# Token-major sum of squares for the RMS norms, and a different split of the expert work done ahead between the top-k and gate phases

A Trainium2 kernel in raw Bass, reviewed for correctness before it was run.

## The reference

~~~python
import math
import jax, jax.numpy as jnp
from jax import lax
import numpy as np
D_MODEL = 1024
BATCH = 1
SEQ = 256
DEPTH = 2
CHUNK = 64
HEAD_DIM = 64
SSM_WIDTH = D_MODEL // 4
ATT_WIDTH = (D_MODEL - SSM_WIDTH) // 2
RET_WIDTH = D_MODEL - SSM_WIDTH - ATT_WIDTH
ATT_HEADS = ATT_WIDTH // HEAD_DIM
RET_HEADS = RET_WIDTH // HEAD_DIM
IN_COLS = 3 * ATT_WIDTH + 4 * RET_WIDTH + SSM_WIDTH
ATT_LEFT_CHUNKS = 8
ATT_BAND = (ATT_LEFT_CHUNKS + 1) * CHUNK
REL_CLIP = 256
ROPE_BASE = 10000.0
SSM_GROUP = 16
SSM_GROUPS = SSM_WIDTH // SSM_GROUP
SSM_STATE = 64
PEER_HEADS = 8
PEER_TOPK = 16
PEER_NKEYS = 128
PEER_QDIM = 256
PEER_N = PEER_NKEYS * PEER_NKEYS
PEER_BLOCK = 128
EPS = 1e-6
kernel_name = 'hybrid_streaming_encoder_block'
def _rms(x):
    xf = x.astype(jnp.float32)
    return xf * lax.rsqrt(jnp.mean(xf * xf, axis=-1, keepdims=True) + EPS)
def rms_norm(x, gain):
    return (_rms(x) * gain.astype(jnp.float32)).astype(x.dtype)
def chunk_attention(q, k, v, rel_bias):
    b, l, h, dh = q.shape
    nc = l // CHUNK
    qc = q.reshape(b, nc, CHUNK, h, dh)
    kc = k.reshape(b, nc, CHUNK, h, dh)
    vc = v.reshape(b, nc, CHUNK, h, dh)
    pad = ((0, 0), (ATT_LEFT_CHUNKS, 0), (0, 0), (0, 0), (0, 0))
    kp = jnp.pad(kc, pad)
    vp = jnp.pad(vc, pad)
    kb = jnp.concatenate([kp[:, j:j + nc] for j in range(ATT_LEFT_CHUNKS + 1)], axis=2)
    vb = jnp.concatenate([vp[:, j:j + nc] for j in range(ATT_LEFT_CHUNKS + 1)], axis=2)
    scores = jnp.einsum('bnqhd,bnkhd->bnhqk', qc, kb).astype(jnp.float32) * (dh ** -0.5)
    qpos = jnp.arange(CHUNK) + ATT_LEFT_CHUNKS * CHUNK
    kpos = jnp.arange(ATT_BAND)
    rel = jnp.clip(qpos[:, None] - kpos[None, :], -REL_CLIP, REL_CLIP) + REL_CLIP
    bias = rel_bias.astype(jnp.float32)[:, rel]
    key_chunk = jnp.arange(nc)[:, None] + (kpos // CHUNK)[None, :] - ATT_LEFT_CHUNKS
    valid = (key_chunk >= 0)[None, :, None, None, :]
    scores = jnp.where(valid, scores + bias[None, None], -1e30)
    p = jax.nn.softmax(scores, axis=-1).astype(v.dtype)
    out = jnp.einsum('bnhqk,bnkhd->bnqhd', p, vb)
    return out.reshape(b, l, h * dh)
def rotary(x, pos):
    d = x.shape[-1]
    half = d // 2
    inv = ROPE_BASE ** (-jnp.arange(half, dtype=jnp.float32) / half)
    ang = pos.astype(jnp.float32)[:, None] * inv[None, :]
    cos = jnp.cos(ang)[None, :, None, :]
    sin = jnp.sin(ang)[None, :, None, :]
    xf = x.astype(jnp.float32)
    x1, x2 = xf[..., :half], xf[..., half:]
    return jnp.concatenate([x1 * cos - x2 * sin, x1 * sin + x2 * cos], axis=-1)
def retention(q, k, v, g):
    b, l, h, d = q.shape
    nc = l // CHUNK
    pos = jnp.arange(l)
    qf = rotary(q, pos)
    kf = rotary(k, pos) * (d ** -0.5)
    vf = v.astype(jnp.float32)
    log_g = jnp.log1p(-jnp.power(2.0, -5.0 - jnp.arange(h, dtype=jnp.float32)))
    idx = jnp.arange(CHUNK, dtype=jnp.float32)
    intra_decay = jnp.exp(log_g[:, None, None] * jnp.abs(idx[:, None] - idx[None, :]))
    k_decay = jnp.exp(log_g[:, None] * (CHUNK - 1 - idx)[None, :])
    q_decay = jnp.exp(log_g[:, None] * (idx + 1.0)[None, :])
    chunk_decay = jnp.exp(log_g * CHUNK)[None, :, None, None]
    qc = qf.reshape(b, nc, CHUNK, h, d)
    kc = kf.reshape(b, nc, CHUNK, h, d)
    vc = vf.reshape(b, nc, CHUNK, h, d)
    s = jnp.einsum('bnqhd,bnkhd->bnhqk', qc, kc) * intra_decay
    y_intra = jnp.einsum('bnhqk,bnkhe->bnqhe', s, vc)
    upd = jnp.einsum('bnkhd,bnkhe,hk->nbhde', kc, vc, k_decay)
    def step(state, u):
        return chunk_decay * state + u, state
    _, s_prev = lax.scan(step, jnp.zeros((b, h, d, d), jnp.float32), upd)
    y_cross = jnp.einsum('bnqhd,nbhde,hq->bnqhe', qc, s_prev, q_decay)
    y = y_intra + y_cross
    mu = jnp.mean(y, axis=-1, keepdims=True)
    var = jnp.mean(jnp.square(y - mu), axis=-1, keepdims=True)
    y = (y - mu) * lax.rsqrt(var + EPS)
    y = y.reshape(b, l, h * d) * jax.nn.silu(g.astype(jnp.float32))
    return y.astype(v.dtype)
def s5_ssm(u, lam_re, lam_im, log_dt, b_re, b_im, c_re, c_im, d_skip, w_glu):
    bsz, l, w = u.shape
    uf = u.astype(jnp.float32).reshape(bsz, l, SSM_GROUPS, SSM_GROUP)
    dt = jnp.exp(log_dt.astype(jnp.float32))[:, None]
    lr = lam_re.astype(jnp.float32)
    li = lam_im.astype(jnp.float32)
    mag = jnp.exp(lr * dt)
    ab_re = mag * jnp.cos(li * dt)
    ab_im = mag * jnp.sin(li * dt)
    den = lr * lr + li * li
    nr, ni = ab_re - 1.0, ab_im
    f_re = (nr * lr + ni * li) / den
    f_im = (ni * lr - nr * li) / den
    br, bi = b_re.astype(jnp.float32), b_im.astype(jnp.float32)
    bb_re = f_re[..., None] * br - f_im[..., None] * bi
    bb_im = f_re[..., None] * bi + f_im[..., None] * br
    bu_re = jnp.einsum('gpc,blgc->blgp', bb_re, uf)
    bu_im = jnp.einsum('gpc,blgc->blgp', bb_im, uf)
    a_re = jnp.broadcast_to(ab_re, bu_re.shape)
    a_im = jnp.broadcast_to(ab_im, bu_im.shape)
    def combine(e1, e2):
        ar1, ai1, br1, bi1 = e1
        ar2, ai2, br2, bi2 = e2
        return (ar2 * ar1 - ai2 * ai1,
                ar2 * ai1 + ai2 * ar1,
                ar2 * br1 - ai2 * bi1 + br2,
                ar2 * bi1 + ai2 * br1 + bi2)
    _, _, x_re, x_im = lax.associative_scan(combine, (a_re, a_im, bu_re, bu_im), axis=1)
    y = (jnp.einsum('gcp,blgp->blgc', c_re.astype(jnp.float32), x_re)
         - jnp.einsum('gcp,blgp->blgc', c_im.astype(jnp.float32), x_im)
         + d_skip.astype(jnp.float32).reshape(SSM_GROUPS, SSM_GROUP) * uf)
    y = jax.nn.gelu(y.reshape(bsz, l, w))
    z = y @ w_glu.astype(jnp.float32)
    out = z[..., :w] * jax.nn.sigmoid(z[..., w:])
    return out.astype(u.dtype)
def peer(h, w_q, subkeys, u_tab, v_tab):
    b, l, dm = h.shape
    t = b * l
    hf = h.reshape(t, dm)
    q = (hf @ w_q).astype(jnp.float32).reshape(t, PEER_HEADS, 2, PEER_QDIM // 2)
    s = jnp.einsum('thsd,hskd->thsk', q, subkeys.astype(jnp.float32))
    top_s, top_i = lax.top_k(s, PEER_TOPK)
    cand_s = top_s[:, :, 0, :, None] + top_s[:, :, 1, None, :]
    cand_i = top_i[:, :, 0, :, None] * PEER_NKEYS + top_i[:, :, 1, None, :]
    best_s, best_pos = lax.top_k(cand_s.reshape(t, PEER_HEADS, PEER_TOPK * PEER_TOPK), PEER_TOPK)
    expert = jnp.take_along_axis(cand_i.reshape(t, PEER_HEADS, PEER_TOPK * PEER_TOPK), best_pos, axis=-1)
    gate = jax.nn.softmax(best_s, axis=-1)
    nblk = t // PEER_BLOCK
    def block(args):
        hb, eb, gb = args
        ub = jnp.take(u_tab, eb, axis=0)
        vb = jnp.take(v_tab, eb, axis=0)
        act = jax.nn.gelu(jnp.einsum('thkd,td->thk', ub, hb).astype(jnp.float32))
        return jnp.einsum('thk,thkd->td', (gb * act).astype(vb.dtype), vb)
    out = lax.map(block, (hf.reshape(nblk, PEER_BLOCK, dm),
                          expert.reshape(nblk, PEER_BLOCK, PEER_HEADS, PEER_TOPK),
                          gate.reshape(nblk, PEER_BLOCK, PEER_HEADS, PEER_TOPK)))
    return out.reshape(b, l, dm).astype(h.dtype)
def setup_inputs(seed: int = 0) -> dict:
    key = jax.random.key(seed)
    ks = jax.random.split(key, 26)
    f32 = jnp.float32
    nrm = lambda k, shape, scale: jax.random.normal(k, shape, f32) * scale
    lam_re = -0.5 + nrm(ks[7], (DEPTH, SSM_GROUPS, SSM_STATE), 0.01)
    lam_im = (jnp.pi * jnp.arange(SSM_STATE, dtype=f32))[None, None, :] + nrm(ks[8], (DEPTH, SSM_GROUPS, SSM_STATE), 0.01)
    log_dt = jax.random.uniform(ks[9], (DEPTH, SSM_GROUPS), f32, math.log(1e-3), math.log(1e-1))
    return {
        'x': nrm(ks[0], (BATCH, SEQ, D_MODEL), 1.0),
        'c': nrm(ks[1], (BATCH, D_MODEL), 1.0),
        'w_ada': nrm(ks[2], (DEPTH, D_MODEL, 6 * D_MODEL), 0.5 * D_MODEL ** -0.5),
        'b_ada': nrm(ks[3], (DEPTH, 6 * D_MODEL), 0.02),
        'norm_mix': 1.0 + nrm(ks[4], (DEPTH, D_MODEL), 0.05),
        'norm_ffn': 1.0 + nrm(ks[5], (DEPTH, D_MODEL), 0.05),
        'w_in': nrm(ks[6], (DEPTH, D_MODEL, IN_COLS), D_MODEL ** -0.5),
        'rel_bias': nrm(ks[10], (DEPTH, ATT_HEADS, 2 * REL_CLIP + 1), 0.2),
        'ssm_lambda_re': lam_re,
        'ssm_lambda_im': lam_im,
        'ssm_log_dt': log_dt,
        'ssm_b_re': nrm(ks[11], (DEPTH, SSM_GROUPS, SSM_STATE, SSM_GROUP), (2 * SSM_GROUP) ** -0.5),
        'ssm_b_im': nrm(ks[12], (DEPTH, SSM_GROUPS, SSM_STATE, SSM_GROUP), (2 * SSM_GROUP) ** -0.5),
        'ssm_c_re': nrm(ks[13], (DEPTH, SSM_GROUPS, SSM_GROUP, SSM_STATE), (2 * SSM_STATE) ** -0.5),
        'ssm_c_im': nrm(ks[14], (DEPTH, SSM_GROUPS, SSM_GROUP, SSM_STATE), (2 * SSM_STATE) ** -0.5),
        'ssm_d': nrm(ks[15], (DEPTH, SSM_WIDTH), 1.0),
        'w_glu': nrm(ks[16], (DEPTH, SSM_WIDTH, 2 * SSM_WIDTH), SSM_WIDTH ** -0.5),
        'merge_gain': 1.0 + nrm(ks[17], (DEPTH, D_MODEL), 0.05),
        'w_out': nrm(ks[18], (DEPTH, D_MODEL, D_MODEL), D_MODEL ** -0.5),
        'peer_w_q': nrm(ks[19], (DEPTH, D_MODEL, PEER_HEADS * PEER_QDIM), D_MODEL ** -0.5),
        'peer_subkeys': nrm(ks[20], (DEPTH, PEER_HEADS, 2, PEER_NKEYS, PEER_QDIM // 2), (PEER_QDIM // 2) ** -0.5),
        'peer_u': nrm(ks[21], (DEPTH, PEER_N, D_MODEL), D_MODEL ** -0.5),
        'peer_v': nrm(ks[22], (DEPTH, PEER_N, D_MODEL), 0.5),
        'final_norm': 1.0 + nrm(ks[23], (D_MODEL,), 0.05),
    }
def reference(x, c, w_ada, b_ada, norm_mix, norm_ffn, w_in, rel_bias, ssm_lambda_re, ssm_lambda_im,
              ssm_log_dt, ssm_b_re, ssm_b_im, ssm_c_re, ssm_c_im, ssm_d, w_glu, merge_gain, w_out,
              peer_w_q, peer_subkeys, peer_u, peer_v, final_norm):
    b, l, dm = x.shape
    sizes = [ATT_WIDTH] * 3 + [RET_WIDTH] * 4 + [SSM_WIDTH]
    splits = [int(v) for v in np.cumsum(sizes)[:-1]]
    cond = jax.nn.silu(c)
    for layer in range(DEPTH):
        mod = (cond @ w_ada[layer] + b_ada[layer])[:, None, :]
        sh1, sc1, g1, sh2, sc2, g2 = jnp.split(mod, 6, axis=-1)
        hmix = rms_norm(x, norm_mix[layer]) * (1.0 + sc1) + sh1
        proj = hmix @ w_in[layer]
        qa, ka, va, qr, kr, vr, gr, us = jnp.split(proj, splits, axis=-1)
        hs = lambda t: t.reshape(b, l, -1, HEAD_DIM)
        att = chunk_attention(hs(qa), hs(ka), hs(va), rel_bias[layer])
        ret = retention(hs(qr), hs(kr), hs(vr), gr)
        ssm = s5_ssm(us, ssm_lambda_re[layer], ssm_lambda_im[layer], ssm_log_dt[layer],
                     ssm_b_re[layer], ssm_b_im[layer], ssm_c_re[layer], ssm_c_im[layer],
                     ssm_d[layer], w_glu[layer])
        merged = jnp.concatenate([_rms(att), ret.astype(jnp.float32), _rms(ssm)], axis=-1)
        merged = (merged * merge_gain[layer].astype(jnp.float32)).astype(x.dtype)
        x = x + g1 * (merged @ w_out[layer])
        hffn = rms_norm(x, norm_ffn[layer]) * (1.0 + sc2) + sh2
        x = x + g2 * peer(hffn, peer_w_q[layer], peer_subkeys[layer], peer_u[layer], peer_v[layer])
    return rms_norm(x, final_norm)
_drawn_inputs = setup_inputs
def setup_inputs(seed=0):
    import zlib
    import numpy as np
    out = dict(_drawn_inputs(seed))
    spreads = {}
    factors = {'ssm_lambda_re': 64.0,
     'ssm_lambda_im': 23.27,
     'ssm_log_dt': 24.531,
     'ssm_b_re': 30.712,
     'ssm_b_im': 32.528,
     'ssm_c_re': 30.944,
     'ssm_c_im': 33.032}
    for name, (base, spread) in spreads.items():
        noise = np.random.default_rng([zlib.crc32(name.encode()), seed]).standard_normal(out[name].shape)
        drawn = base * np.exp(spread * noise) if base else spread * noise
        out[name] = __import__('jax').numpy.asarray(drawn.astype(out[name].dtype))
    for name, factor in factors.items():
        out[name] = (out[name] * factor).astype(out[name].dtype)
    return out
~~~

## The kernel before

This version passed the check below.

Parts that the change does not touch are left out, as marked.

~~~python
import math
from contextlib import ExitStack
import numpy as np
import concourse.bass as bass
from concourse import mybir
F32 = mybir.dt.float32
F32R = mybir.dt.float32r
U32 = mybir.dt.uint32
BF16 = mybir.dt.bfloat16
ALU = mybir.AluOpType
ACT = mybir.ActivationFunctionType
AX = mybir.AxisListType
P = 128
L = 2
D = 1024
T = 256
KT = D // P
TT = T // P
CHUNK = 64
HD = 64
NH = 6
AW = NH * HD
SW = 256
STATES = 64
GCH = 16
ST = 16 * STATES // P
IN_COLS = 3 * AW + 4 * AW + SW
IN_TILES = IN_COLS // P
PH = 8
NK = 128
TOPK = 16
NE = NK
EPS = 1e-6
NEG = -1e30
MT_FIRST, MT_LAST = (0, 1, 2, 6, 7), (3, 4, 5)
MT_AT = dict(zip(MT_FIRST + MT_LAST, (0, 256, 512, 768, 1024, 1536, 1792, 2048)))
LAG = 2
PAIRS = [(0, 2, 16, 0), (2, 4, 8, 32), (4, 8, 4, 48), (8, 16, 1, 64)]
NCAND = 72
TWO_PI_HI = 6.28125
TWO_PI_LO = 2.0 * math.pi - 6.28125
ROUND = 1.5 * 2.0 ** 23
PI = 3.1415925
A_TOP = 11
A_RING = 11
A_GATE = 9
AHEAD = A_TOP + A_GATE
TAIL_RING = 9
NM = NE - AHEAD
AHEAD_TILE = 82
FETCH_TILE = 40
AHEAD_AT = (5, 8, 11, 14)
COND_TILE = 24
ADA_TILE = 26
N_ADA = 40
N_LATER = 96 - N_ADA
C_BADA, C_NMIX, C_NFFN, C_GAIN, C_D, C_LRE, C_LIM, C_LDT = 0, 48, 56, 64, 72, 74, 82, 90
C_ALL = 98
SH1, SC1, G1, SH2, SC2, G2 = range(6)
def trunk(nc, xT, c, cols, fcol, w_ada, w_in, w_out, w_q, w_glu, rel_bias, b_re, b_im, c_re, c_im,
          subkeys, u_tab, v_tab, ident_c, iota_c, decay_c, rope_c, perm_c, mask_c, outT):
    ctx = ExitStack()
    with ctx:
# ... lines 64 to 66 left out
        def sem(name):
            return ctx.enter_context(nc.semaphore(name))
        WT = at("gates_T", 0, [P, NE, T])
        HT = at("h_T", 0, [P, KT, T])
        MERGED = at("merged", 16384, [P, TT, D])
        QA = at("q_att_T", 10240, [P, 2, 3, T])
        KA = at("k_att_T", 2816, [P, 3, T])
        VA = at("v_att", 3584, [P, TT, AW])
        QK = at("qk_ret_T", 4352, [P, 6, T])
        VR = at("v_ret", 5888, [P, TT, AW])
        GR = at("g_ret", 6656, [P, TT, AW])
        UT = at("u_ssm_T", 7424, [P, 2, T])
        SQ = at("squares", 7936, [P, KT, T])
        SAB = at("scores_ab", 7936, [P, NH * (P + T)])
        SA = SAB[:, 0:NH * P].rearrange("p (h t) -> p h t", h=NH)
        SB = SAB[:, NH * P:].rearrange("p (h t) -> p h t", h=NH)
        PT = at("probs_T", 10240, [P, 18, P])
# ... lines 84 to 87 left out
        BIAS = at("rel_bias_rows", 17152, [P, NH, T])
        ROPE = at("rope", 18688, [P, 2, T])
        YSQ = at("y_squares", 19968, [P, 2 * NH, HD])[:, :, :]
        YR = at("y_ret", 19200, [P, TT, AW])
        ROT = at("rotated", 19968, [P, 6, T])
        QM = at("q_ret_masked", 21760, [P, 2, 3, T])
        MT = at("merged_T", 21504, [P, KT, T])
        DIAG = at("rstd_diagonal", 50688, [P, TT, P])
        RS = at("rstd", 53064, [P, TT])
        ADAN = at("next_w_ada_ring", 0, [P, 4, D])
        ADA = at("w_ada_ring", 24576, [P, 8, D])
        QT = at("query_T", 2048, [P, 2, T])
        SUBT = at("subkeys_T", 4096, [P, 16, NK])
        KS = at("key_scores", 6144, [P, TT, 16, NK])
        CAND = at("candidates", 10240, [P, 2, 2, NCAND])
        PICKW = at("picked_keys", 10752, [P, 2, TOPK, TT, P], BF16)
        COUNT = at("rows_passed", 18944, [P, TT * P])
# ... lines 105 to 107 left out
        BEST = at("best", 15872, [P, TT, PH, TOPK])
        POS = at("best_pos", 16128, [P, TT, PH, TOPK], U32)
        PF = at("best_pos_f", 16384, [P, TT, PH, TOPK])
        PM = at("past_64", 16640, [P, TT, PH, TOPK])
        AF = at("pos_a_f", 16896, [P, TT, PH, TOPK])
        BF = at("pos_b_f", 17152, [P, TT, PH, TOPK])
        GATE = at("gates", 17408, [P, TT, P])
        GSUM = at("gate_sum", 18176, [P, TT, PH])
        ACC = at("mixed", 2048, [P, TT, D])
        X = at("x_T", 32768, [P, KT, T])
        UH = at("u_hi", 38912, [P, 2, KT, P], F32R)
        UL = at("u_lo", 40960, [P, 2, KT, P], F32R)
        VH = at("v_hi", 43008, [P, 2, D], F32R)
        VL = at("v_lo", 45056, [P, 2, D], F32R)
        HB = at("h_hi_lo", 47104, [P, 2, KT, T], F32R)
        HH = HB[:, 0, :, :]
        HL = HB[:, 1, :, :]
        TRIG = [[(at("cos_0", 38912, [P, 4, T]), at("sin_0", 39936, [P, 4, T])),
# ... lines 126 to 128 left out
        ZRE = at("z_re", 40960, [P, 4, T])
        ZIM = at("z_im", 41984, [P, 4, T])
        TA = at("tmp_a", 43008, [P, 4, T])
        TB = at("tmp_b", 44032, [P, 4, T])
        CFRE = at("cf_re", 45056, [P, ST, 32])
        CFIM = at("cf_im", 46080, [P, ST, 32])
        BTRE = at("b_re_T", 47104, [P, 2, P])
        BTIM = at("b_im_T", 47360, [P, 2, P])
        WGLU = at("w_glu_sb", 47616, [P, 2, 2 * SW])
        YG = at("y_gelu_T", 48640, [P, 2, T])
        BRAW = at("b_raw", 49152, [P, 2, 2, STATES])
        CRAW = at("c_raw", 49408, [P, 2, ST, GCH])
        CTMP = at("c_tmp", 49664, [P, 4, ST, GCH])
        ZG = at("z_gate", 50176, [P, TT, SW])
        CB = at("cond", 23552, [P, D])
        RING = at("weight_ring", 34816, [P, 4, D])
        CBN = at("next_cond", 4096, [P, D])
        RAWU = [at(f"u_ahead_{a}", 2560 if a == 10 else 19200 + 1024 * a, [P, KT, P]) for a in range(A_TOP)]
        GEA = at("gelu_ahead", 29440, [P, A_TOP, T])
        H32 = at("h_fp32", 45056, [P, KT, T])
        RAWG = (at("u_ahead_even", 43008, [P, KT, P]), RING[:, 3, :].rearrange("p (k n) -> p k n", n=P))
        GEG = at("gelu_ahead_late", 44032, [P, 4, T])
        GER = at("gelu_back", 5120, [P, AHEAD, T])
        GHA = at("gated_ahead_hi", 10240, [P, AHEAD, T], F32R)
        GLA = at("gated_ahead_lo", 15360, [P, AHEAD, T], F32R)
        V_AT = (0, 1024, 2048, 3072, 4096, 20480, 21504, 22528, 23552)
        RAWV = [at(f"v_tail_{a}", o, [P, D]) for a, o in enumerate(V_AT)]
        KEPT = nc.dram_tensor("gelu_kept", (L, P, AHEAD, T), F32, kind="Internal").ap()
        SCR = at("scratch_row", 43008, [P, D])
        ANGLE = [at("angles", 44032, [P, 4, T]), at("next_angles", 28672, [P, 4, T])]
        TURNS = [at("turns", 10240, [P, 4, T]), at("next_turns", 29696, [P, 4, T])]
        WQH = at("w_q_hi", 38912, [P, 2, KT, P], F32R)
        WQL = at("w_q_lo", 40960, [P, 2, KT, P], F32R)
        OHA = at("onehot_gate", 38912, [P, 4, 4, P])
        OHB = at("onehot_key", 40960, [P, 4, 4, P])
        GE = at("gelu", 51200, [P, 2, T])
        G32 = at("gated", 51712, [P, T])
        GH = at("gated_hi", 51968, [P, T], F32R)
        GL = at("gated_lo", 52224, [P, T], F32R)
        ONES = at("ones", 51200, [P, P])
        IOTA = at("iota", 51328, [P, T])
        IDENT = at("ident", 51584, [P, P])
        SELT = at("picks_T", 51712, [P, 3, T])
        COLS = at("cols", 52480, [P, L, C_ALL])
        FCOL = at("final_gain", 52680, [P, KT])
        MODS = [at("mod", 52688, [P, 6, KT]), at("next_mod", 53072, [P, 6, KT])]
        AMP = at("amp", 52736, [P, KT])
        MASK = at("masks", 52944, [P, 10])
        SM = at("softmax_stat", 52752, [P, 4, 12])
        SV = at("ssm_vec", 52800, [P, 15, ST])
        ADA8 = at("ada_dots", 52928, [P, KT])
        POOL_GROUPS = (0, 3, 6)
        ACT_GROUPS = (1, 3, 5, 7)
        KB = len(POOL_GROUPS)
        KEY4 = at("key_columns", 52960, [P, 4, 8])
        ZERO4 = at("zeros", 52992, [P, 4])
        IDENTB = at("ident_bf16", 53000, [P, P], BF16)
        RMS = at("rms_stat", 52936, [P, 4])
        PS = ctx.enter_context(nc.psum_tensor("ps", [P, 8, 512], F32))
# ... lines 188 to 307 left out
        NSTREAM = IN_TILES + KT + 16
# ... lines 309 to 316 left out
        LATE_STORES = [len(range(i, A_GATE, 4)) for i in range(4)]
# ... lines 318 to 321 left out
        TILE_IN, TILE_OUT, TILE_Q = 0, IN_TILES, IN_TILES + KT
        IN_ORDER = [21, 22, 9, 10, 11, 12, 13, 14, 0, 1, 2, 3, 4, 5, 6, 7, 8, 15, 16, 17, 18, 19, 20]
        ADA_BEHIND = [16 + min(8, 2 * max(0, n - 3)) for n in range(15)] + [26, 28, 30, 32, 32, 32, 32, 32, 32, 40]
        N_PROJ = 20
        block = ctx.enter_context(nc.Block())
        @block.sync
        def _(sp):
            for l in range(L):
# ... lines 330 to 356 left out
                if l == 0:
# ... lines 358 to 362 left out
                    sp.dma_start(X[:, :, :], xT.rearrange("(k p) t -> p k t", p=P)).then_inc(in_x, 16)
                    sp.dma_start(IDENT[:, :], ident_c).then_inc(in_const, 16)
                    sp.dma_start(FCOL[:, :], fcol).then_inc(in_small, 16)
                    sp.dma_start(MASK[:, :], mask_c).then_inc(in_small, 16)
                    for m in range(4, 16):
                        ada(m)
                def ahead_late(i):
                    sp.dma_start(RAWG[i % 2][:, :, :], u_tab[l, NM + A_TOP + i].rearrange("p (k n) -> p k n", n=P)).then_inc(
                        in_late[i % 2], 16)
                for n in range(4):
# ... lines 373 to 385 left out
                for n in range(4, NSTREAM):
# ... lines 387 to 393 left out
                    if n == TILE_Q + 3:
                        sp.wait_ge(ada_used, N_ADA)
                        for a in range(A_TOP):
                            sp.dma_start(RAWU[a][:, :, :], u_tab[l, NM + a].rearrange("p (k n) -> p k n", n=P)).then_inc(in_ahead[a // 2], 16)
                        ahead_late(0)
                for v in (0, 1):
                    for e in (0, 1):
# ... lines 401 to 404 left out
                        sp.wait_ge(wq_split, l * 16 + last - TILE_Q + 1)
                        sp.dma_start(RING[:, slot, :], (v_tab if v else u_tab)[l, e]).then_inc(in_ring[slot], 16)
                sp.wait_ge(wq_split, l * 16 + 13)
                ahead_late(1)
                sp.wait_ge(ahead_gelu, l * AHEAD + 8)
                sp.dma_start(KEPT[l, :, 0:8, :], GEA[:, 0:8, :]).then_inc(kept_most, 16)
                sp.wait_ge(ahead_gelu, l * AHEAD + A_TOP)
                sp.dma_start(KEPT[l, :, 8:A_TOP, :], GEA[:, 8:A_TOP, :]).then_inc(kept_rest, 16)
                for i in range(A_GATE):
                    sp.wait_ge(ahead_mm, l * AHEAD + A_TOP + i + 1)
                    if i + 2 < A_GATE:
                        ahead_late(i + 2)
                    elif i % 2:
                        sp.dma_start(RING[:, 3, :], v_tab[l, 1]).then_inc(in_ring[3], 16)
                    sp.wait_ge(ahead_gelu, l * AHEAD + A_TOP + i + 1)
                    sp.dma_start(KEPT[l, :, A_TOP + i, :], GEG[:, i % 4, :]).then_inc(kept_late[i % 4], 16)
                def expert_tile(e, b):
                    sp.wait_ge(u_split, e + (l * NM + 1))
# ... lines 423 to 434 left out
                def back(e):
                    a = e - FETCH_TILE
                    if a == 0:
# ... lines 438 to 440 left out
                        for i in range(4):
                            sp.wait_ge(kept_late[i], 16 * LATE_STORES[i] * (l + 1))
                    sp.dma_start(GER[:, a:a + 2, :], KEPT[l, :, a:a + 2, :]).then_inc(in_back, 16)
                expert_tiles(0, COND_TILE)
                if l == 0:
# ... lines 446 to 452 left out
                    expert_tiles(COND_TILE + N_LATER, NM - 2)
                else:
                    expert_tiles(COND_TILE, FETCH_TILE)
                    for e in range(FETCH_TILE, FETCH_TILE + AHEAD):
# ... lines 457 to 462 left out
                for a in range(AHEAD):
                    if a == 4:
                        sp.wait_ge(g_prod, (l + 1) * NM)
                        sp.dma_start(IOTA[:, :], iota_c).then_inc(in_iota, 16)
                        sp.dma_start(IDENT[:, :], ident_c).then_inc(in_const, 16)
                    if a >= TAIL_RING:
                        sp.wait_ge(v_split, l * NE + NM + a - TAIL_RING + 1)
                    sp.dma_start(RAWV[a % TAIL_RING][:, :], v_tab[l, NM + a]).then_inc(in_tail[a % TAIL_RING], 16)
                sp.wait_ge(v_used, (l + 1) * NE)
            for half in range(2):
                k = half * KT // 2
                sp.wait_ge(normed, 2 * L * KT + k + KT // 2)
                sp.dma_start(outT.rearrange("(k p) t -> p k t", p=P)[:, k:k + KT // 2, :],
                             HT[:, k:k + KT // 2, :]).then_inc(out_done, 16)
            sp.wait_ge(out_done, 32)
        @block.tensor
        def _(pe):
            mm = nc.tensor.matmul
            def sum_squares(n, ks=range(KT)):
                pe.wait_ge(ones_ready, n // 2 + 1)
                bank = 4 * (n % 2)
                for k in ks:
                    pe.wait_ge(squared, n * KT + k + 1)
                    last = mm(PS[:, bank, 0:T], ONES[:, :], SQ[:, k, :], start=(k == 0), stop=(k == KT - 1))
                if k == KT - 1:
                    last.then_inc(sumsq, 1)
                    pe.wait_ge(diag_done, n + 1)
                    for t in range(TT):
                        last = mm(PS[:, bank + 2, t * P:(t + 1) * P], ONES[:, :], DIAG[:, t, :], start=True, stop=True)
                    last.then_inc(rstd_mm, 1)
            for l in range(L):
                pe.wait_ge(in_const, 16 * (l + 1))
                sum_squares(2 * l)
                loaded = set()
                def tile(n):
                    slot, value = ring_pos(l, n)
                    if n not in loaded:
                        pe.wait_ge(in_ring[slot], value)
                        loaded.add(n)
                    return RING[:, slot, :].rearrange("p (k n) -> p k n", n=P)
                def project(j):
                    bank = 5 + j % 3
                    if j >= 3:
                        pe.wait_ge(proj_ev, l * N_PROJ + j - 2)
                    w = tile(j)
                    for k in range(KT):
                        if j == 0:
                            pe.wait_ge(h_done, l * KT + k + 1)
                        last = mm(PS[:, bank, 0:T], w[:, k, :], HT[:, k, :], start=(k == 0), stop=(k == KT - 1))
                    last.then_inc(proj_mm, 1)
                def project_wide(tiles):
# ... lines 514 to 526 left out
                def ssm_input(u):
                    if u:
                        pe.wait_ge(bu_ev, 2 * l + 1)
                        pe.wait_ge(proj_ev, l * N_PROJ + 2)
                    else:
                        pe.wait_ge(bt_done, l + 1)
                        pe.wait_ge(proj_ev, l * N_PROJ + 1)
# ... lines 534 to 645 left out
                def ahead(a):
# ... lines 647 to 649 left out
                    if a >= 2:
                        pe.wait_ge(ahead_gelu, l * AHEAD + a - 1)
                    for k in range(KT):
                        last = mm(PS[:, 2 + a % 2, 0:T], RAWU[a][:, k, :], H32[:, k, :], start=(k == 0), stop=(k == KT - 1))
# ... lines 654 to 670 left out
                key_scores(15)
                for a in range(len(AHEAD_AT), A_TOP - 1):
                    ahead(a)
                pe.wait_ge(ident_ready, 1)
                for side in range(2):
# ... lines 676 to 681 left out
                    if side == 0:
                        pe.wait_ge(gates_ready, l + 1)
                        for t in range(TT):
                            nc.tensor.transpose(PS[:, t, 2 * P:3 * P], GATE[:, t, :], IDENT[:, :])
                        ahead(A_TOP - 1)
                last.then_inc(pickt_mm, 1)
                def gates(c, i):
                    g = l * 64 + i * 8 + c
                    if c in ACT_GROUPS:
                        pe.wait_ge(onehot_gated, l * 32 + i * 4 + ACT_GROUPS.index(c) + 1)
                    else:
                        pe.wait_ge(onehot, g + 1)
                    if c in POOL_GROUPS:
# ... lines 695 to 699 left out
                    last.then_inc(w_mm, 1)
                def ahead_step(i, k):
                    if k == 0:
                        pe.wait_ge(in_late[i % 2], 16 * (len(range(i % 2, A_GATE, 2)) * l + i // 2 + 1))
                        pe.wait_ge(ahead_gelu, l * AHEAD + A_TOP + i - 1)
                    last = mm(PS[:, 4 + i % 2, 0:T], RAWG[i % 2][:, k, :], H32[:, k, :], start=(k == 0), stop=(k == KT - 1))
                    if k == KT - 1:
                        last.then_inc(ahead_mm, 1)
                for k in range(KT):
                    ahead_step(0, k)
                pe.wait_ge(pickt, l + 1)
                for i in range(8):
                    for c in range(8):
                        gates(c, i)
                        ahead_step(i + 1, c)
                def scores(e, b, first):
                    pe.wait_ge(u_split, e + 1)
                    if not first:
                        pe.wait_ge(s_sum, e - 1)
                    both = PS[:, 4 + b, :].rearrange("p (s t) -> p s t", s=2)
                    for k in range(KT):
                        if k == KT - 1:
                            mm(PS[:, 4 + b, 0:T], UL[:, b, k, :], HH[:, k, :], start=False, stop=False)
                        last = mm(both, UH[:, b, k, :], HB[:, :, k, :], start=(k == 0), stop=(k == KT - 1))
                        if k < KT - 1:
                            mm(PS[:, 4 + b, 0:T], UL[:, b, k, :], HH[:, k, :], start=False, stop=False)
                    last.then_inc(s_mm, 1)
                def add_up(gh, gl, b, start=False, stop=False):
                    for t in range(TT):
                        for n, (g, v) in enumerate(((gh, VH), (gh, VL), (gl, VH))):
                            for d in range(2):
                                last = mm(PS[:, 2 * t + d, :], g[:, t * P:(t + 1) * P], v[:, b, d * 512:(d + 1) * 512],
                                          start=start and n == 0, stop=stop and n == 2)
                        if stop and t == 0:
                            last.then_inc(acc_half, 1)
                    last.then_inc(v_used, 1)
                def add_experts(e, b, start=False):
                    pe.wait_ge(v_split, e + (l * AHEAD + 1))
                    pe.wait_ge(g_ready, e + 1)
                    add_up(GH, GL, b, start)
                def add_ahead(a):
                    if a == 0:
                        pe.wait_ge(ahead_split, (l + 1) * AHEAD)
                    pe.wait_ge(v_split, l * NE + NM + a + 1)
                    add_up(GHA[:, a, :], GLA[:, a, :], a % 2, stop=(a == AHEAD - 1))
                E0 = l * NM
                pe.wait_ge(w_ev, (l + 1) * 64)
                scores(E0, 0, True)
                scores(E0 + 1, 1, l == 0)
                add_experts(E0, 0, start=True)
                scores(E0 + 2, 0, False)
                add_experts(E0 + 1, 1)
                with pe.Fori(1, NM // 2 - 1) as i:
                    for b in (0, 1):
                        scores(i * 2 + (E0 + b + 1), 1 - b, False)
                        add_experts(i * 2 + (E0 + b), b)
                scores(E0 + NM - 1, 1, False)
                add_experts(E0 + NM - 2, 0)
                add_experts(E0 + NM - 1, 1)
                for a in range(AHEAD):
                    add_ahead(a)
                pe.wait_ge(in_const, 16 * (l + 2))
                for t in range(TT):
                    if t == 0:
                        pe.wait_ge(acc_ev, l + 1)
                    else:
                        pe.wait_ge(acc_ev1, 2 * (l + 1))
                    for k in range(KT):
                        o = 2048 + k * T + t * P
                        last = nc.tensor.transpose(ps[:, o:o + P], ACC[:, t, k * P:(k + 1) * P], IDENT[:, :])
                        if t == TT - 1 and k == KT // 2 - 1:
                            last.then_inc(acc_mm, 1)
# ... lines 772 to 774 left out
        def _(pool):
# ... lines 776 to 783 left out
            for l in range(L):
# ... lines 785 to 821 left out
                for b in range(KB):
# ... lines 823 to 825 left out
                    if b == KB - 1:
                        pool.wait_ge(key_onehot, done + 1)
                        copy_keys(0, 32)
                    else:
                        copy_keys(b + 1, 4 * POOL_GROUPS[b + 1])
                    key_onehots(b)
# ... lines 832 to 850 left out
        def _(act):
# ... lines 852 to 856 left out
            def norm(n):
                for k in range(KT):
                    if n == 0:
                        act.wait_ge(in_x, 16)
                    else:
                        act.wait_ge(x_ready, (n - 1) * KT + k + 1)
                    fn(SQ[:, k, :], X[:, k, :], ACT.Square).then_inc(squared, 1)
                act.wait_ge(var_done, n + 1)
                fn(RS[:, :], RS[:, :], ACT.Sqrt).then_inc(std_done, 1)
                if n % 2:
                    w_q_high(n // 2, 1)
# ... lines 868 to 871 left out
            for l in range(L):
# ... lines 873 to 878 left out
                def ssm_sine(l):
                    act.wait_ge(ssm_a, 3 * l + 1)
                    fn(SV[:, 6, :], SV[:, 5, :], ACT.Sin)
                    fn(SV[:, 7, :], SV[:, 5, :], ACT.Sin, scale=0.5).then_inc(ssm_s, 1)
                def trig(l, u, step):
                    cos, sin = TRIG[l][u]
                    if step == 0:
                        act.wait_ge(ssm_a, 3 * l + 2 + u)
                        fn(cos[:, :, :], sin[:, :, :], ACT.Sin, scale=0.5).then_inc(act_step, 1)
                    elif step == 1:
                        act.wait_ge(act_step, 4 * l + 2 * u + 1)
# ... lines 890 to 892 left out
                    else:
                        act.wait_ge(act_step, 4 * l + 2 * u + 2)
                        fn(cos[:, :, :], cos[:, :, :], ACT.Copy, scale=-2.0, bias=1.0).then_inc(ssm_s, 1)
                if l == 0:
                    act.wait_ge(in_cols, 16)
# ... lines 898 to 910 left out
                def taken(j):
                    o, scale = place[j]
                    act.wait_ge(proj_mm, l * N_PROJ + j + 1)
                    if scale is None:
                        for parity in range(2):
                            last = fn(o[:, parity, :], PS[:, 5 + j % 3, 0:T], ACT.Copy, scale=MASK[:, 6 + parity:7 + parity])
                        last.then_inc(proj_ev, 1)
                    else:
                        fn(o, PS[:, 5 + j % 3, 0:o.shape[-1]], ACT.Copy).then_inc(proj_ev, 1)
                for j in range(5):
# ... lines 921 to 946 left out
                for part, ks in enumerate((MT_FIRST, MT_LAST)):
                    act.wait_ge(mt_mm, 2 * l + part + 1)
                    for k in ks:
                        last = fn(MT[:, k, :], ps[:, MT_AT[k]:MT_AT[k] + T], ACT.Copy,
                                  scale=COLS[:, l, C_GAIN + k:C_GAIN + k + 1])
                    last.then_inc(mt_ev, 1)
                w_q_high(l, 0)
# ... lines 954 to 960 left out
                def gelu_ahead(a):
                    act.wait_ge(ahead_mm, l * AHEAD + a + 1)
                    fn(GEA[:, a, :], PS[:, 2 + a % 2, 0:T], ACT.Gelu_apprx_tanh).then_inc(ahead_gelu, 1)
                for n in range(16):
                    act.wait_ge(q_mm, l * 16 + n + 1)
# ... lines 966 to 975 left out
                fn(GATE[:, :, :], GATE[:, :, :], ACT.Exp).then_inc(gate_exp, 1)
                for a in range(6, A_TOP):
                    gelu_ahead(a)
                act.wait_ge(pickt_mm, l + 1)
                fn(SELT[:, :, :].rearrange("p a (t k) -> p a t k", t=TT), PS[:, 0:TT, 0:3 * P].rearrange("p t (a k) -> p a t k", a=3),
                   ACT.Copy).then_inc(pickt, 1)
                def apply_gates(c, i, tok):
                    act.wait_ge(onehot, l * 64 + i * 8 + c + 1)
                    for q in range(4):
                        last = fn(OHA[:, c % 4, q, :], OHA[:, c % 4, q, :], ACT.Copy, scale=SELT[:, 2, tok + q:tok + q + 1])
                    last.then_inc(onehot_gated, 1)
                def gates(c, i, tok):
                    act.wait_ge(w_mm, l * 64 + i * 8 + c + 1)
                    fn(WT[:, :, tok:tok + 4], PS[:, c % 4, :].rearrange("p (t i) -> p i t", t=4), ACT.Copy).then_inc(w_ev, 1)
                def gelu_late(i):
                    act.wait_ge(ahead_mm, l * AHEAD + A_TOP + i + 1)
                    if i >= 4 or l:
                        act.wait_ge(kept_late[i % 4], 16 * (LATE_STORES[i % 4] * l + i // 4))
                    fn(GEG[:, i % 4, :], PS[:, 4 + i % 2, 0:T], ACT.Gelu_apprx_tanh).then_inc(ahead_gelu, 1)
                act.wait_ge(pickt, l + 1)
                act.wait_ge(kept_most, 16 * (l + 1))
                act.wait_ge(kept_rest, 16 * (l + 1))
                for i in range(8):
                    for c in range(8 + LAG):
                        if c in ACT_GROUPS:
                            apply_gates(c, i, i * 32 + 4 * c)
                        if c >= LAG:
                            gates(c - LAG, i, i * 32 + 4 * (c - LAG))
                        if c == LAG:
                            gelu_late(i)
                gelu_late(A_GATE - 1)
                E0 = l * NM
                def u_high(e, b, i):
                    slot, n = expert_pos(l, 0, b)
                    act.wait_ge(in_ring[slot], i * 16 + n * 16)
                    return fn(UH[:, b, :, :], RING[:, slot, :].rearrange("p (k n) -> p k n", n=P), ACT.Copy).then_inc(u_hi, 1)
                def v_high(e, b, i):
                    slot, n = expert_pos(l, 1, b)
                    act.wait_ge(in_ring[slot], i * 16 + n * 16)
                    return fn(VH[:, b, :], RING[:, slot, :], ACT.Copy).then_inc(v_hi, 1)
                def gelu(e, b):
                    act.wait_ge(s_mm, e + 1)
                    fn(GE[:, b, :], PS[:, 4 + b, T:2 * T], ACT.Copy).then_inc(s_low, 1)
                    act.wait_ge(s_sum, e + 1)
                    return fn(GE[:, b, :], GE[:, b, :], ACT.Gelu_apprx_tanh).then_inc(gelu_done, 1)
                u_high(E0, 0, 0)
                for e in (0, 1):
                    if e == 1:
                        act.wait_ge(s_mm, E0 + 1)
                    u_high(E0 + e + 1, (e + 1) % 2, (e + 1) // 2)
                    v_high(E0 + e, e, 0)
                    gelu(E0 + e, e)
                def expert_tiles(start, stop):
                    with act.Fori(start // 2, stop // 2) as i:
                        for b in (0, 1):
                            act.wait_ge(s_mm, i * 2 + (E0 + b))
                            u_high(i * 2 + (E0 + b + 1), 1 - b, i + b)
                            act.wait_ge(v_used, i * 2 + (l * NE + b - 1))
                            v_high(i * 2 + (E0 + b), b, i)
                            act.wait_ge(g_ready, i * 2 + (E0 + b - 1))
                            gelu(i * 2 + (E0 + b), b)
                if l < L - 1:
                    expert_tiles(2, COND_TILE)
                    act.wait_ge(in_c, 16 * (l + 2))
                    fn(CBN[:, :], CBN[:, :], ACT.Silu).then_inc(cond_done, 1)
                    expert_tiles(COND_TILE, NM - 2)
                else:
                    expert_tiles(2, NM - 2)
                for e in (NM - 2, NM - 1):
# ... lines 1045 to 1047 left out
                    act.wait_ge(v_used, l * NE + e - 1)
                    v_high(E0 + e, e % 2, NM // 2 - 1)
                    act.wait_ge(g_ready, E0 + e - 1)
                    gelu(E0 + e, e % 2)
# ... lines 1052 to 1065 left out
                fn(ACC[:, 0, :], ps[:, 0:D], ACT.Copy).then_inc(acc_ev, 1)
                act.wait_ge(v_used, l * NE + NE)
                fn(ACC[:, 1, 512:D], ps[:, D + 512:2 * D], ACT.Copy).then_inc(acc_ev1, 1)
            norm(2 * L)
        @block.vector
        def _(dve):
            v = nc.vector
            steps = [0]
            def link(ins):
                steps[0] += 1
                ins.then_inc(dve_step, 1)
                dve.wait_ge(dve_step, steps[0])
            def rms(n):
                dve.wait_ge(sumsq, n + 1)
                bank = 4 * (n % 2)
                if n == 0:
                    dve.wait_ge(in_const, 16)
                for t in range(TT):
                    last = v.tensor_tensor_reduce(out=DIAG[:, t, :], in0=PS[:, bank, t * P:(t + 1) * P], in1=IDENT[:, :],
                                                  scale=1.0 / D, scalar=EPS, op0=ALU.mult, op1=ALU.add,
                                                  accum_out=RS[:, t:t + 1])
                last.then_inc(var_done, 1)
                dve.wait_ge(std_done, n + 1)
                link(v.reciprocal(RS[:, :], RS[:, :]))
                for t in range(TT):
                    last = v.tensor_scalar(DIAG[:, t, :], IDENT[:, :], RS[:, t:t + 1], None, ALU.mult)
                last.then_inc(diag_done, 1)
            def norm(n, gain, behind=None):
                dve.wait_ge(rstd_mm, n + 1)
                for k in range(KT):
                    v.scalar_tensor_tensor(HT[:, k, :], X[:, k, :], gain[:, k:k + 1], PS[:, 4 * (n % 2) + 2, 0:T], ALU.mult,
                                           ALU.mult).then_inc(normed, 1)
                    if behind and k >= 2:
                        behind(k - 2)
                if behind:
                    dve.wait_ge(normed, (2 * l + 2) * KT)
                    behind(KT - 2)
                    behind(KT - 1)
            def wrap(out, x, k, step):
# ... lines 1105 to 1110 left out
                elif step == 3:
                    link(v.scalar_tensor_tensor(out, k, -TWO_PI_LO, out, ALU.mult, ALU.add))
                else:
                    v.tensor_scalar(out, out, PI, -PI, ALU.min, ALU.max).then_inc(ssm_a, 1)
            def top16(rows, taken=None):
# ... lines 1116 to 1120 left out
                for half in range(2):
# ... lines 1122 to 1129 left out
                    if half == 0:
                        for r, (src, rest, vals, _) in enumerate(rows):
                            dve.wait_ge(*wrote[r])
                            ins = v.match_replace(rest, vals[:, o], src, -3.0e38)
                            if taken and r == len(rows) - 1:
                                ins.then_inc(taken[0], 1)
                                wrote[r] = taken
                            else:
                                stage(r, ins)
                dve.wait_ge(dve_step, steps[0])
            v.memset(ONES[:, :], 1.0).then_inc(ones_ready, 1)
            for l in range(L):
                def ssm_angle(l):
# ... lines 1143 to 1148 left out
                def angles(l, u, step):
                    x, k, sin = ANGLE[l][:, :, :], TURNS[l][:, :, :], TRIG[l][u][1][:, :, :]
                    if step == 0:
                        dve.wait_ge(in_iota, 16 * (l + 1))
                        link(v.tensor_tensor(x, IOTA[:, :].unsqueeze(1).to_broadcast([P, 4, T]),
                                             SV[:, 5, 4 * u:4 * u + 4].unsqueeze(2).to_broadcast([P, 4, T]), ALU.mult))
                    else:
                        wrap(sin, x, k, step - 1)
                    if step == 5:
# ... lines 1158 to 1183 left out
                def ada(i):
                    for j in range(8):
                        dve.wait_ge(in_ada[j], (i + 1) * 16)
                        v.tensor_tensor_reduce(out=ADA[:, j, :], in0=ADA[:, j, :], in1=CB[:, :], scale=1.0, scalar=0.0,
                                               op0=ALU.mult, op1=ALU.add, accum_out=ADA8[:, j:j + 1]).then_inc(ada_used, 1)
                    dve.wait_ge(ada_used, (i + 1) * 8)
                    v.tensor_tensor(MODS[0][:, i, :], ADA8[:, :], COLS[:, 0, i * 8:i * 8 + 8], ALU.add).then_inc(mod_done, 1)
# ... lines 1191 to 1205 left out
                if l == 0:
                    v.tensor_copy(IDENTB[:, :], IDENT[:, :]).then_inc(ident_ready, 1)
                    for part in range(3):
                        ssm_factors(0, part)
                    for step in range(6):
                        angles(0, 1, step)
                for u in range(2):
                    COS, SIN = TRIG[l][u]
# ... lines 1214 to 1291 left out
                link(v.reduce_sum(SM[:, 3, :], YSQ, AX.X))
                v.tensor_scalar(SM[:, 3, :], SM[:, 3, :], 1.0 / HD, EPS, ALU.mult, ALU.add).then_inc(mvar, 1)
                dve.wait_ge(ao_mm, l + 1)
                for t in range(TT):
# ... lines 1296 to 1303 left out
                v.tensor_scalar(RMS[:, 2:4], RMS[:, 2:4], 1.0 / SW, EPS, ALU.mult, ALU.add)
                v.tensor_scalar(RMS[:, 0:2], RMS[:, 0:2], 1.0 / AW, EPS, ALU.mult, ALU.add).then_inc(mvar, 1)
                dve.wait_ge(mstd, 2 * l + 1)
                link(v.reciprocal(SM[:, 3, :], SM[:, 3, :]))
# ... lines 1308 to 1449 left out
                def later_ada(m, n, mod, bias):
                    for j in range(8):
# ... lines 1452 to 1456 left out
                        v.tensor_tensor_reduce(out=ADAN[:, j % 4, :], in0=ADAN[:, j % 4, :], in1=CBN[:, :], scale=1.0,
                                               scalar=0.0, op0=ALU.mult, op1=ALU.add,
                                               accum_out=ADA8[:, j:j + 1]).then_inc(ada_used, 1)
                    dve.wait_ge(ada_used, n + 8)
                    v.tensor_tensor(mod, ADA8[:, :], bias, ALU.add).then_inc(mod_done, 1)
# ... lines 1462 to 1497 left out
                v.tensor_copy(ACC[:, 1, 0:512], ps[:, D:D + 512]).then_inc(acc_ev1, 1)
                v.memset(ONES[:, :], 1.0).then_inc(ones_ready, 1)
                for k in range(KT):
                    if k % 4 == 0:
# ... lines 1502 to 1542 left out
_ORDER = ["xT", "c", "cols", "fcol", "w_ada", "w_in", "w_out", "w_q", "w_glu", "rel_bias", "b_re", "b_im", "c_re",
          "c_im", "subkeys", "u_tab", "v_tab", "ident_c", "iota_c", "decay_c", "rope_c", "perm_c", "mask_c"]
def kernel(**inputs):
# ... lines 1546 to 1551 left out
    for name in _ORDER:
        a = np.ascontiguousarray(data[name])
        arrays[f"in_{name}_dram"] = a
        args.append(nc.dram_tensor(f"in_{name}_dram", a.shape, mybir.dt.from_np(a.dtype), kind="ExternalInput").ap())
    out = nc.dram_tensor("out_T_dram", (D, T), F32, kind="ExternalOutput")
# ... lines 1557 to 1560 left out
~~~

## The change

The norm statistics now use the squares as the stationary operand and a single column of ones as the moving operand. Each token's sum therefore lands on its own partition, and one small Vector instruction replaces the two diagonal reductions. One ahead expert moves from the top-k phase to the gate phase (`A_TOP` 10, `A_GATE` 10). Its matmuls run after the last gate step, and its gelu is placed behind the first splits of the main expert loop so that ScalarE does not stand idle.

~~~diff
--- before.py
+++ after.py
@@ -40,11 +40,11 @@
 TWO_PI_HI = 6.28125
 TWO_PI_LO = 2.0 * math.pi - 6.28125
 ROUND = 1.5 * 2.0 ** 23
 PI = 3.1415925
-A_TOP = 11
-A_RING = 11
-A_GATE = 9
+A_TOP = 10
+A_RING = 10
+A_GATE = 10
 AHEAD = A_TOP + A_GATE
 TAIL_RING = 9
 NM = NE - AHEAD
 AHEAD_TILE = 82
@@ -482,9 +482,11 @@
                 pe.wait_ge(ones_ready, n // 2 + 1)
                 bank = 4 * (n % 2)
                 for k in ks:
                     pe.wait_ge(squared, n * KT + k + 1)
-                    last = mm(PS[:, bank, 0:T], ONES[:, :], SQ[:, k, :], start=(k == 0), stop=(k == KT - 1))
+                    for t in range(TT):
+                        last = mm(PS[:, bank + t, 0:1], SQ[:, k, t * P:(t + 1) * P], ONES[:, 0:1], start=(k == 0),
+                                  stop=(k == KT - 1))
                 if k == KT - 1:
                     last.then_inc(sumsq, 1)
                     pe.wait_ge(diag_done, n + 1)
                     for t in range(TT):
@@ -711,8 +713,10 @@
                 for i in range(8):
                     for c in range(8):
                         gates(c, i)
                         ahead_step(i + 1, c)
+                for k in range(KT):
+                    ahead_step(A_GATE - 1, k)
                 def scores(e, b, first):
                     pe.wait_ge(u_split, e + 1)
                     if not first:
                         pe.wait_ge(s_sum, e - 1)
@@ -744,8 +748,9 @@
                     add_up(GHA[:, a, :], GLA[:, a, :], a % 2, stop=(a == AHEAD - 1))
                 E0 = l * NM
                 pe.wait_ge(w_ev, (l + 1) * 64)
                 scores(E0, 0, True)
+                pe.wait_ge(ahead_gelu, (l + 1) * AHEAD)
                 scores(E0 + 1, 1, l == 0)
                 add_experts(E0, 0, start=True)
                 scores(E0 + 2, 0, False)
                 add_experts(E0 + 1, 1)
@@ -1002,9 +1007,9 @@
                         if c >= LAG:
                             gates(c - LAG, i, i * 32 + 4 * (c - LAG))
                         if c == LAG:
                             gelu_late(i)
-                gelu_late(A_GATE - 1)
+                gelu_late(A_GATE - 2)
                 E0 = l * NM
                 def u_high(e, b, i):
                     slot, n = expert_pos(l, 0, b)
                     act.wait_ge(in_ring[slot], i * 16 + n * 16)
@@ -1022,9 +1027,14 @@
                 for e in (0, 1):
                     if e == 1:
                         act.wait_ge(s_mm, E0 + 1)
                     u_high(E0 + e + 1, (e + 1) % 2, (e + 1) // 2)
-                    v_high(E0 + e, e, 0)
+                    if e == 0:
+                        v_high(E0, 0, 0)
+                        gelu_late(A_GATE - 1)
+                    else:
+                        act.wait_ge(kept_late[(A_GATE - 1) % 4], 16 * LATE_STORES[(A_GATE - 1) % 4] * (l + 1))
+                        v_high(E0 + 1, 1, 0)
                     gelu(E0 + e, e)
                 def expert_tiles(start, stop):
                     with act.Fori(start // 2, stop // 2) as i:
                         for b in (0, 1):
@@ -1077,15 +1087,11 @@
                 dve.wait_ge(dve_step, steps[0])
             def rms(n):
                 dve.wait_ge(sumsq, n + 1)
                 bank = 4 * (n % 2)
+                v.tensor_scalar(RS[:, :], PS[:, bank:bank + TT, 0], 1.0 / D, EPS, ALU.mult, ALU.add).then_inc(var_done, 1)
                 if n == 0:
                     dve.wait_ge(in_const, 16)
-                for t in range(TT):
-                    last = v.tensor_tensor_reduce(out=DIAG[:, t, :], in0=PS[:, bank, t * P:(t + 1) * P], in1=IDENT[:, :],
-                                                  scale=1.0 / D, scalar=EPS, op0=ALU.mult, op1=ALU.add,
-                                                  accum_out=RS[:, t:t + 1])
-                last.then_inc(var_done, 1)
                 dve.wait_ge(std_done, n + 1)
                 link(v.reciprocal(RS[:, :], RS[:, :]))
                 for t in range(TT):
                     last = v.tensor_scalar(DIAG[:, t, :], IDENT[:, :], RS[:, t:t + 1], None, ALU.mult)
~~~

## The check

The check is the build for the chip, then a run in the instruction-level simulator with its race detector on. The run must end, and the outputs must be finite and agree with the reference within bounds. The ways it can end:

A. it passes
B. a data race: two accesses to the same memory (SBUF, PSUM or DRAM) that nothing orders, a PSUM bank conflict among them
C. a semaphore race: a wait that different increments can meet, or an increment or clear that is not ordered with a wait and can change what the wait sees
D. deadlock or hang: instructions wait on each other for ever, whether the build finds the cycle, the simulator stops, or the run times out
E. NaN or inf turns up in an output or on the way
F. wrong values: finite, but they differ from the reference by more than the check allows
G. a read of memory that was never written or still holds another tile's data, or an access out of bounds
H. the build refuses the kernel: no space, an operand or instruction that the hardware rules do not allow, or a check of the builder such as low-precision accumulation
I. the chip stops the program with an error

## The review, before the run

**Sum of squares.** `mm(PS[:, bank + t, 0:1], SQ[:, k, t * P:(t + 1) * P], ONES[:, 0:1], ...)` gives out[token, 0] = Σ over partitions, so `RS[p, t]` belongs to token t·128+p. That is the token the diagonal reduction picked before. The two groups interleave over k but sit in separate banks, so neither `start` clears the other's written bits. `sumsq` rides on the last t=1 matmul, and matmuls finish in order. The Vector read `PS[:, bank:bank + TT, 0]` is [P, 2], matching `RS`. PE waits for `diag_done` before it goes on, so later bank writes follow that read.

**New banks 1 and 5.** For even n, banks 0 and 1 held the expert sums. PE waits for `acc_ev` (ScalarE's copy of `ps[:, 0:D]`) and `acc_ev1` before it reaches the next norm, so bank 1 is free. For odd n the new bank is 5. In-projection uses `5 + j % 3`, but everything there is consumed before the last part of `merged` can be transposed. The w_out banks are not shown. The expert result sits in banks 4–7 while the even norm sums in 0 and 1, which suggests by mirror image that w_out uses 0–3. If w_out rotated over 5–7, bank 5 would clash.

**A_TOP = 10.** `RAWU` covers 19200..29440. `GEA` then takes 2560 words and ends at 32000, below X at 32768. `ahead(9)` uses bank 3 and waits for eight gelus, which frees bank 3 from a=7. Gates start after `pickt`, which ScalarE issues after `gelu_ahead(9)`.

**A_GATE = 10, counts.**
- `in_late[0]` and `in_late[1]` each get five loads per layer, and the formula gives 5l + i//2 + 1.
- `LATE_STORES` becomes 3, 3, 2, 2, which matches stores 0..9 over four slots.
- In SP's loop, i=8 does nothing in the `elif` and i=9 loads `v_tab[l, 1]` into ring slot 3 once, after `ahead_mm` reaches 20. That load therefore follows the last read of `RAWG[1]`.
- PE runs late steps 0, 1..8 and 9. ScalarE runs gelus 0..7, 8 and 9.

**PSUM 4 and 5.** `scores(E0)` writes bank 4. `gelu_late(8)` precedes `u_high(E0)` on ScalarE, and `u_split` depends on that. `scores(E0 + 1)` writes bank 5 after the new `pe.wait_ge(ahead_gelu, (l + 1) * AHEAD)`.

**Deadlock.** `gelu_late(9)` needs `ahead_mm` 20 and the store of i=5. The splits ahead of it need only ring tiles already requested. PE's step 9 needs `gelu_late(7)`. No cycle found.

**VH over RAWG and GEG.** `VH[0]` lies on `RAWG[0]`, last read by step 8, which `gelu_late(8)` has waited for. `VH[1]` (44032..45056) lies on all four `GEG` slots. The new wait names only slot 1, the store of i=9. Stores 6, 7 and 8 have no wait visible on ScalarE. The earlier version also had none visible there and passed. At e=1, `u_high(E0 + 2)` also waits for a ring tile that SP issues after every store. Whether that suffices depends on hidden waits or on how the checker orders a DMA queue.

**Least trusted: VL over H32.** `H32` is 45056..47104 and so is `VL`. Before, `v_high(E0)` followed the gelu that had waited for the last `ahead_mm`, so a Vector wait on `v_hi` implied that PE had finished with `H32`. Now `v_high(E0, 0, 0)` comes before `gelu_late(A_GATE - 1)`, while `ahead_step(9, k)` may still be reading `H32`. If the undisplayed Vector code writes `VL[:, 0]` on `v_hi` alone, that is a race. If it waits on `ahead_mm`, it is safe. The author did add guards for bank 5 and `GEG`, which argues that the overlaps were walked through.

**Numerics.** Both forms are fp32 sums, so only rounding can move.

A 0.56, B 0.29, C 0.01, D 0.04, E 0.01, F 0.05, G 0.02, H 0.02, I 0.00.

Forecast: A

## The result

The version failed with a data race.

~~~text
RaceCondition: Single-core race (core 0)
WRITE(v_lo_99) without proper synchronization with prior op READ(h_fp32_137) which is PE instruction #1383, but this WRITE is only synchronized with PE instructions through #1382.
Prior Instruction I-3055 :  PE Matmult wait:S[ahead_gelu_done]>=18 out=[dt.float32@ps_set+2560:[[4096, 128], [1, 256]]] in=[dt.float32@h_fp32_137_set:[[2048, 128], [1, 256]], dt.float32@weight_ring_124_set+3072:[[4096, 128], [1, 128]]] start_tensor_calc=True stop_tensor_calc=False tile_size=(128, 128) tile_position=(0, 0) 
Current Instruction I-9053 : DVE TensorTensor wait:S[v_hi_done]>=1 out=[dt.float32r@v_lo_99_set:[[2048, 128], [1, 1024]]] in=[dt.float32@weight_ring_124_set+2048:[[4096, 128], [1, 1024]], dt.float32@v_hi_98_set:[[2048, 128], [1, 1024]]] op=AluOpType.subtract  update:S[v_split_done]++1
~~~

## The repair

A later version passed the same check. Against the failing version:

~~~diff
--- before.py
+++ after.py
@@ -1433,18 +1433,20 @@
                     if not first:
                         dve.wait_ge(v_used, e + l * AHEAD)
                     v.tensor_copy(GH[:, :], G32[:, :]).then_inc(g_hi, 1)
                     dve.wait_ge(g_hi, e + 1)
                     v.tensor_tensor(GL[:, :], G32[:, :], GH[:, :].bitcast(F32), ALU.subtract).then_inc(g_ready, 1)
                 dve.wait_ge(w_ev, (l + 1) * 64)
                 u_low(E0, 0)
                 for e in (0, 1):
                     u_low(E0 + e + 1, (e + 1) % 2)
+                    if e == 0:
+                        dve.wait_ge(ahead_mm, (l + 1) * AHEAD)
                     v_low(E0 + e, e)
                     gated(E0 + e, e, e, first=(e == 0))
                 def expert_tiles(start, stop):
                     with dve.Fori(start // 2, stop // 2) as i:
                         for b in (0, 1):
                             u_low(i * 2 + (E0 + b + 1), 1 - b)
                             v_low(i * 2 + (E0 + b), b)
                             gated(i * 2 + (E0 + b), b, i * 2 + b)
                 def gate_ahead(t):
~~~

## Why

**The shared memory.** `H32 = at("h_fp32", 45056, [P, KT, T])` and `VL = at("v_lo", 45056, [P, 2, D], F32R)` both cover words 45056 to 47104. `VL[:, 0]` lies over `H32` for k = 0..3, and `VL[:, 1]` over k = 4..7.

**Before the change.** With `A_TOP` 11 and `A_GATE` 9, the last ahead matmuls were `ahead_step(8, k)`, which bring `ahead_mm` to 20 per layer. ScalarE ran `gelu_late(A_GATE - 1)`, waiting for that 20, before any `u_high` or `v_high`. An increment of `v_hi` therefore implied that PE had finished reading `H32`. The Vector write of `VL` was ordered by that chain.

**After the change.** PE gains a tenth late step, `ahead_step(A_GATE - 1, k)`, after the gate loop. ScalarE's order becomes `gelu_late(A_GATE - 2)`, `u_high(E0)`, `u_high(E0 + 1)`, `v_high(E0, 0, 0)`, and only then `gelu_late(A_GATE - 1)`. In layer 0, `gelu_late(8)` waits for `ahead_mm` ≥ 10 + 8 + 1 = 19. So `v_hi` = 1 proves only that late step 8 is complete; step 9 may still be waiting or running.

**Matching the message.** The PE read waits for `ahead_gelu_done` ≥ 18. The code's wait is `l * AHEAD + A_TOP + i - 1`, which gives 18 for l = 0, i = 9. Three more fields agree:
- The output at `ps`+2560 is bank 5, that is 4 + 9 % 2.
- The weights at `weight_ring`+3072 are slot 3, that is `RAWG[1]`.
- `start_tensor_calc=True` at the first 256 words of `h_fp32` is k = 0.

The matmul is therefore the first of late step 9. The Vector write is `VL[:, 0]`, behind `v_hi_done` ≥ 1. It subtracts `v_hi` from ring slot 2. Being ordered through PE #1382 but not #1383 fits an order that ends at step 8. The Vector wait `dve.wait_ge(w_ev, (l + 1) * 64)` does not help, because the last gate matmul also precedes step 9 on PE.

**How it can go wrong in time.** Step 9 also waits for `in_late[1]`, whose load `ahead_late(9)` is issued only after `ahead_mm` reaches 18. No line printed makes ScalarE or VectorE wait for that load on the way to the first `v_low`. By those lines VectorE can write `VL[:, 0]` while PE still waits for its weights.

**The repair.** Before `v_low` for e = 0, `dve.wait_ge(ahead_mm, (l + 1) * AHEAD)` makes VectorE wait for the increment on the last matmul of step 9. Matmuls finish in order, so every ahead matmul's read of `H32` in that layer is then done. This is a real order, not a silenced check.

It is needed only at e = 0. At e = 1, `v_high(E0 + 1, 1, 0)` already follows `gelu_late(9)`, which waits for the full count. VectorE also runs in order behind the new wait. No cycle arises: step 9's own waits are for an earlier gelu and for a load that SP issues after late step 7, and neither needs this Vector step. The `if e == 0:` merely picks the trip.

**What has nothing to do with it.** The token-major sum of squares, PE's new `ahead_gelu` wait for bank 5 and ScalarE's new `kept_late` wait stay unchanged in the version that passed. No run isolates any of them. Why the stores from the other `GEG` slots need no shown ScalarE wait is not settled by the lines printed.

## On a chip

It could do harm on a chip: if VectorE writes `VL[:, 0]` before PE has read `H32` for k = 0..3, the last ahead expert's scores come out wrong and nothing stalls the writer. This rests on the code and on the Trainium skill, "Trainium Architecture — The Big Picture", which says that engines run independently and that unsynchronised access to the same memory is a real hazard. How often the timing would lose on a chip is not run.

## The review in hindsight

The review named the exact cause as its least trusted place: `VL` over `H32`, with `v_high(E0, 0, 0)` now ahead of the last late gelu while `ahead_step(9, k)` may still read. It gave B 0.29 and still forecast A.

The step that went wrong is "The author did add guards for bank 5 and `GEG`, which argues that the overlaps were walked through." Those guards sit on PE and ScalarE and protect other memory. They say nothing about a Vector write.

The body of `v_low` is left out, so the review could not read its wait. The diff still carried evidence. Its only Vector hunk is in `rms`, so any protecting wait had to be there already. In the earlier version `v_hi` alone implied `ahead_mm` = 20, so an explicit wait there would have been redundant. The shown facts thus favoured a missing wait over a hidden one.

Its other doubts, the bank 5 clash and the `GEG` stores, were not the first failure, and the repaired version passed without touching them.

## What to carry to other kernels

When work is moved past an instruction whose semaphore other engines wait on, write down what that semaphore used to prove and what it proves now. Then check every later writer over the moved work's operands, on engines the change does not edit as well. Where an order held only through a chain that the change breaks, give the overwriting engine its own wait on a count that the last read raises when it completes, as the repair does with `ahead_mm`, and check this for each engine that reads.
